# A change to a kernel

A Trainium2 kernel in Tile for eight cores. Each change is traced through the code before it is run; then its result is given, and at the end why.

## The inputs

From the reference program:

~~~python
D_MODEL = 2048
BATCH = 1
SEQ = 128
DEPTH = 1
DEC_BATCH = 1
DEC_SEQ = 512
PAST_LEN = 128
GRID_W = 64
N_HEADS = 8
QK_NOPE_DIM = 128
ROPE_DIM = 64
V_DIM = 128
KV_RANK = 256
ATTN_W = N_HEADS * V_DIM
CONV_W = D_MODEL - ATTN_W
CONV_K = 3
Q_COLS = N_HEADS * (QK_NOPE_DIM + ROPE_DIM)
IN_COLS = Q_COLS + KV_RANK + ROPE_DIM + 3 * CONV_W
D_FF = -(-8 * D_MODEL // (3 * 256)) * 256
Q_BLOCK = 128
ROPE_THETA = 10000.0
EPS = 1e-6
kernel_name = "hybrid_mla_shortconv_diffusion_step"
_drawn_inputs = setup_float32
def setup_float32(seed: int = 0) -> dict:
    key = jax.random.key(0)
    ks = jax.random.split(key, 24)
    f32 = jnp.float32
    def nrm(k, shape, s=1.0):
        return jax.random.normal(k, shape, f32) * s
    def gain(k, shape):
        return 1.0 + 0.05 * jax.random.normal(k, shape, f32)
    return {
        'x_prompt': nrm(ks[0], (BATCH, SEQ, D_MODEL)),
        'x_sample': nrm(ks[1], (DEC_BATCH, DEC_SEQ, D_MODEL)),
        'cache_ckv': nrm(ks[2], (DEC_BATCH, DEPTH, PAST_LEN, KV_RANK)),
        'cache_krope': nrm(ks[3], (DEC_BATCH, DEPTH, PAST_LEN, ROPE_DIM)),
        'c': nrm(ks[4], (DEC_BATCH, D_MODEL)),
        'c_ctx': nrm(ks[5], (D_MODEL,)),
        'w_ada': nrm(ks[6], (DEPTH, D_MODEL, 6 * D_MODEL), 0.5 * D_MODEL ** -0.5),
        'b_ada': nrm(ks[7], (DEPTH, 6 * D_MODEL), 0.02),
        'g_norm1': gain(ks[8], (DEPTH, D_MODEL)),
        'w_in': nrm(ks[9], (DEPTH, D_MODEL, IN_COLS), D_MODEL ** -0.5),
        'g_kv': gain(ks[10], (DEPTH, KV_RANK)),
        'w_uk': nrm(ks[11], (DEPTH, KV_RANK, N_HEADS, QK_NOPE_DIM), KV_RANK ** -0.5),
        'w_uv': nrm(ks[12], (DEPTH, KV_RANK, N_HEADS, V_DIM), KV_RANK ** -0.5),
        'w_conv': nrm(ks[13], (DEPTH, CONV_K, CONV_W), CONV_K ** -0.5),
        'g_attn_out': gain(ks[14], (DEPTH, ATTN_W)),
        'g_conv_out': gain(ks[15], (DEPTH, CONV_W)),
        'w_out': nrm(ks[16], (DEPTH, D_MODEL, D_MODEL), D_MODEL ** -0.5),
        'g_norm2': gain(ks[17], (DEPTH, D_MODEL)),
        'w_gate_up': nrm(ks[18], (DEPTH, D_MODEL, 2 * D_FF), D_MODEL ** -0.5),
        'w_down': nrm(ks[19], (DEPTH, D_FF, D_MODEL), D_FF ** -0.5),
        'g_final': gain(ks[20], (D_MODEL,)),
    }
def setup_float32(seed=0):
    import zlib
    import numpy as np
    out = dict(_drawn_inputs(seed))
    spreads = {}
    factors = {'cache_krope': 3.351, 'g_attn_out': 5.654, 'g_conv_out': 5.62, 'g_norm2': 4.099}
    for name, (base, spread) in spreads.items():
        noise = np.random.default_rng([zlib.crc32(name.encode()), seed]).standard_normal(out[name].shape)
        drawn = base * np.exp(spread * noise) if base else spread * noise
        out[name] = __import__('jax').numpy.asarray(drawn.astype(out[name].dtype))
    for name, factor in factors.items():
        out[name] = (out[name] * factor).astype(out[name].dtype)
    return out
def setup_inputs():
    return {k: jnp.asarray(v).astype(jnp.bfloat16) for k, v in setup_float32(0).items()}
~~~

## The kernel

This version passes the check below. Parts that the changes do not touch are left out, as marked.

~~~python
import numpy as np
import ml_dtypes
from concourse import mybir
import concourse.bass as bass
BF = mybir.dt.bfloat16
F32 = mybir.dt.float32
AF = mybir.ActivationFunctionType
ALU = mybir.AluOpType
AX = mybir.AxisListType
EPS = 1e-6
ALL8 = ("core_a", "core_b", "hbm")
GROUPS = [list(range(8))]
SCALE = float((128 + 64) ** -0.5)
def input_shard_spec():
    return {
        "x_sample": (None, ALL8, None),
        "x_prompt": (None, ALL8, None),
        "g_norm1": (None, ALL8),
        "g_norm2": (None, ALL8),
        "g_attn_out": (None, ALL8),
        "g_conv_out": (None, ALL8),
        "w_conv": (None, None, ALL8),
# ... lines 23 to 27 left out
def _constants():
    bf = ml_dtypes.bfloat16
    ident = np.eye(128, dtype=np.float32)
    rot = np.zeros((128, 3, 64), np.float32)
# ... lines 32 to 38 left out
    wide = np.zeros((128, 48), np.float32)
    for p in range(128):
        wide[p, 16 + p % 16] = 1.0
    selg = np.zeros((128, 2, 128), np.float32)
    for r in range(8):
        for g in range(2):
            selg[r * 2 + g, g, 16 * r:16 * r + 16] = 1.0
    cb = np.concatenate([ident, rot.reshape(128, 192), wide, selg.reshape(128, 256)], axis=1).astype(bf)
    rows = np.repeat(np.arange(8, dtype=np.float32), 64)
    cols = np.tile(np.arange(64, dtype=np.float32), 8)
    inv = (np.float32(10000.0) ** (-np.arange(16, dtype=np.float32) / np.float32(16))).astype(np.float32)
# ... lines 50 to 57 left out
def kernel(tc, ins, outs):
    nc = tc.nc
    PE, ACT, DVE, PL, SP = nc.tensor, nc.scalar, nc.vector, nc.gpsimd, nc.sync
# ... lines 61 to 63 left out
    def dep(inst, after):
        tc.add_manual_dep(inst.ins, after.ins.name,
                          mybir.DependencyInfo(mybir.DependencyClass.Sync, mybir.DependencyReason.DATA),
                          reason="pace")
    with tc.sbuf_pool(name="sb", bufs=1) as pool, \
# ... lines 69 to 71 left out
        def at(name, shape, dt, off):
            return pool.tile(shape, dt, name=name, offset=off)
        def nbytes(shape, dt):
            n = 1
            for s in shape[1:]:
                n *= s
            n *= 4 if dt == F32 else 2
            return (n + 63) // 64 * 64
        class Region:
            def __init__(self, size):
                self.base = top[0]
                self.size = size
                top[0] += size
                self.cur = 0
            def reset(self):
                self.cur = 0
            def __call__(self, name, shape, dt):
                t = at(name, shape, dt, self.base + self.cur)
                self.cur += nbytes(shape, dt)
                assert self.cur <= self.size, (name, self.cur, self.size)
                return t
        def big():
            return psb.tile([128, 1024], F32, name="big")
        def small(shape, dt):
            return pss.tile(shape, dt, name="small")
        R1 = Region(47104)
        R1b = Region(32768)
        R2 = Region(46 * 1024)
        RM = Region(20480)
        RY = Region(20608)
        RP = Region(212800 - top[0])
        cb = RP("cb", [128, 624], BF)
        ident = cb[:, 0:128]
        rotm = cb[:, 128:320].rearrange("p (a d) -> p a d", a=3)
        wide = cb[:, 320:368]
        selg = cb[:, 368:624].rearrange("p (g q) -> p g q", g=2)
        ones_c = RP("ones_c", [128, 1], BF)
        ones_h = RP("ones_h", [8, 128], BF)
        ones_d = RP("ones_d", [8, 128], BF)
        mhalf = RP("mhalf", [128, 1], F32)
        eps_t = RP("eps_t", [128, 1], F32)
        vecT = RP("vecT", [128, 21], F32)
        xr = RP("xr", [128, 2, 8, 80], BF)
        sgc = RP("sgc", [128, 32], F32)
        cT = RP("cT", [128, 2, 16], BF)
        blk = RP("blk", [128, 2, 2, 2], F32)
        modg = RP("modg", [128, 8, 8], F32)
        modT = RP("modT", [128, 3, 2, 2], F32)
        g2row = RP("g2row", [2, 256], BF)
        b2row = RP("b2row", [2, 256], BF)
        g2all = RP("g2all", [16, 256], BF)
        G2 = RP("G2", [128, 2, 256], F32)
        gF = RP("gF", [128, 256], BF)
        gkv = RP("gkv", [80, 256], BF)
        st = RP("st", [128, 64], F32)
        wo = RP("wo", [128, 16, 256], BF)
        x2 = RP("x2", [128, 2, 640], F32)
        X2o = RP("X2o", [128, 5, 256], BF)
        Rn = RP("Rn", [128, 640], F32)
        rowc = RP("rowc", [1, 640], BF)
        rowa = RP("rowa", [1, 640], BF)
        rowy = RP("rowy", [1, 640], BF)
        rg_c = RP("rg_c", [8, 640], BF)
        rg_a = RP("rg_a", [8, 640], BF)
        rg_y = RP("rg_y", [8, 640], BF)
        crow = RP("crow", [32, 128], BF)
        cg = RP("cg", [128, 8, 2, 80], BF)
        yl = [RP(f"yl{m}", [128, 642], BF) for m in range(2)]
        sqt = RP("sqt", [128, 640], BF)
        bias = RP("bias", [128, 8], F32)
# ... lines 142 to 144 left out
        ada1 = [R1(f"ada1_{a}", [128, 16, 256], BF) for a in range(2)]
        x_own = R1("x_own", [80, 2048], BF)
        xhat = R1("xhat", [80, 2048], BF)
        wckv = R1("wckv", [128, 16, 320], BF)
        wq = R1("wq", [128, 16, 256], BF)
        adaX = [ada1[0], ada1[1], at("ada_2", [128, 16, 256], BF, R1.base + 24576), at("ada_5", [128, 16, 256], BF, R1.base + 24576 + 10240)]
        ckT = at("ckT", [128, 2, 640], BF, R1.base + 16384 + 4096)
        hown = R1("hown", [128, 16, 80], BF)
        wcv = [R1b(f"wcv{i}", [128, 16, 128], BF) for i in range(3)]
        hg = [R1b(f"hg{i}", [128, 8, 4, 80], BF) for i in range(4)]
        mc = RM("mc", [128, 8, 640], BF)
# ... lines 156 to 158 left out
        rowsB = R2("rowsB", [7, 128], BF)
# ... lines 160 to 171 left out
        V = R2("V", [128, 6, 128], BF)
# ... lines 173 to 175 left out
        P = [R2(f"P{i}", [128, 640], BF) for i in range(5)]
        PT = R2("PT", [128, 5, 512], BF)
# ... lines 178 to 180 left out
        cvr = R2("cvr", [128, 640], BF)
        cvs = R2("cvs", [128, 640], BF)
# ... lines 183 to 186 left out
        yc = R2("yc", [128, 641], F32)
        pid = SP.partition_id()
        ACT.dma_start(out=x_own[0:64, :], in_=ins["x_sample"][0])
        ACT.dma_start(out=x_own[64:80, :], in_=ins["x_prompt"][0])
        ACT.dma_start(out=cb[:], in_=cb_d[:, :])
        ACT.dma_start(out=crow[0:16, :], in_=ins["c_ctx"].rearrange("(k p) -> k p", p=128))
        ACT.dma_start(out=crow[16:32, :], in_=ins["c"][0].rearrange("(k p) -> k p", p=128))
        ACT.preload_act_table_set("natural_log_exp_and_others")
        PL.memset(eps_t[:], EPS)
        PL.memset(mhalf[:], -0.5)
# ... lines 197 to 202 left out
        def ada_src(a, k0, k1):
            return ins["w_ada"][0, k0 * 128:k1 * 128, bass.ds(pid * 256 + a * 2048, 256)].rearrange("(k p) n -> p k n", p=128)
        GN1, BAD, GN2, GAT, GCV, WCV = 0, 2, 14, 16, 17, 18
# ... lines 206 to 213 left out
        def w_in_src(c0, n, dyn, k0=0, k1=16):
            c = bass.ds(pid * dyn + c0, n) if dyn else slice(c0, c0 + n)
            return ins["w_in"][0, k0 * 128:k1 * 128, c].rearrange("(k p) n -> p k n", p=128)
        def ld_wq(k0, k1):
            return SP.dma_start(out=wq[:, k0:k1, :], in_=w_in_src(0, 256, 192, k0, k1))
        ld_wq(0, 8)
        ld_wq(8, 12)
        def rsq(dst, src, tmp):
            n = src.shape[0]
            ACT.activation(tmp, src, AF.Ln, bias=eps_t[0:n, :])
            ACT.activation(dst, tmp, AF.Exp, scale=-0.5)
        def warm(n, cols=512):
            pw = small([128, 512], F32)
            for _ in range(n):
                PE.matmul(pw[:, 0:cols], lhsT=ident, rhs=cb[:, 0:cols], start=True, stop=True)
# ... lines 229 to 235 left out
        pt = small([128, 32], BF)
# ... lines 237 to 246 left out
        pm = big()
        pmv = pm[:].rearrange("p (m x) -> p m x", m=2)
        def ada_mm(a, h):
            for m in range(2):
                for k in range(8 * h, 8 * h + 8):
                    PE.matmul(pmv[:, m, 2 * a:2 * a + 2], lhsT=ada1[a][:, k, m * 128:(m + 1) * 128], rhs=cT[:, :, k],
                              start=(k == 0), stop=(k == 15))
# ... lines 254 to 260 left out
        pt = small([128, 14], BF)
        PE.transpose(pt[:], rowsA[:], ident[0:14, 0:14])
        DVE.tensor_copy(vecT[:, 0:14], pt[:])
        ada_mm(0, 0)
        ada_mm(0, 1)
        def bcol(a):
            return vecT[:, BAD:BAD + 12].rearrange("p (m a) -> p m a", m=2)[:, :, a].unsqueeze(2).broadcast_to([128, 2, 2])
        DVE.tensor_tensor(blk[:, :, 0, :], pmv[:, :, 2:4], bcol(1), ALU.add)
        DVE.scalar_tensor_tensor(blk[:, :, 0, :], blk[:, :, 0, :], 1.0,
                                 vecT[:, GN1:GN1 + 2].unsqueeze(2).broadcast_to([128, 2, 2]), ALU.add, ALU.mult)
        blk_done = DVE.tensor_tensor(blk[:, :, 1, :], pmv[:, :, 0:2], bcol(0), ALU.add)
        cc_cm = tc.collective(
            replica_groups=GROUPS, sems=16,
            shared_outs=[modg[:]] + [t[:] for t in hg] + [xr[:], cg[:], mc[:], ma[:], rg_c[:], rg_a[:], rg_y[:], g2all[:], X2o[:]]
            + [t[:] for t in yg])
        cc = cc_cm.__enter__()
        sem = iter(cc.sems)
        def send(out, in_, **kw):
            s = next(sem)
            n = cc.remote_dma_broadcast_einops(out, in_, remote_sem=s, **kw)
            cc.wait_inc(s, n, acquire=[out])
        send(modg[:], blk[:].rearrange("p m a g -> p (m a g)"), repeat="R p x -> S p R x")
        mv = modg[:].rearrange("p r (m a g) -> p (r m) a g", m=2, a=2)
        mods = []
        for c in range(4):
            n = 2 if c == 0 else 4
            for g, lo, hi in ((1, 0, 64), (0, 64, 80)):
                k = 4 * c
                hv = hown[:, k:k + n, lo:hi]
                DVE.tensor_tensor(hv, hv, mv[:, k:k + n, 0, g].unsqueeze(2).broadcast_to([128, n, hi - lo]), ALU.mult)
                last = DVE.tensor_tensor(hv, hv, mv[:, k:k + n, 1, g].unsqueeze(2).broadcast_to([128, n, hi - lo]), ALU.add)
                for k in range(4 * c + n, 4 * c + 4):
                    ACT.activation(hown[:, k, lo:hi], hown[:, k, lo:hi], AF.Identity, bias=mv[:, k, 1, g:g + 1], scale=mv[:, k, 0, g:g + 1])
            mods.append(last)
            send(hg[c][:], hown[:, 4 * c:4 * c + 4, :], repeat="R p k t -> S p R k t")
        dep(ld_wq(12, 16), mods[0])
        for h in range(2):
            dep(SP.dma_start(out=wckv[:, 8 * h:8 * h + 8, :], in_=w_in_src(1536, 320, 0, 8 * h, 8 * h + 8)), mods[3])
        for h in range(2):
            PL.tensor_copy(wq[:, 8 * h:8 * h + 8, 192:256], wckv[:, 8 * h:8 * h + 8, 256:320])
        def ld_conv(i, after=None):
            for h in range(2):
                d = SP.dma_start(out=wcv[i][:, 8 * h:8 * h + 8, :], in_=w_in_src(1856 + 1024 * i, 128, 128, 8 * h, 8 * h + 8))
                if after is not None:
                    dep(d, after)
        ld_conv(2)
        SP.dma_start(out=gkv[:], in_=ins["g_kv"][0:1, :].broadcast_to([80, 256]))
        SP.dma_start(out=cos_f[:], in_=cf_d[0:64, 0:1024])
        pt = small([128, 7], BF)
        PE.transpose(pt[:], rowsB[:], ident[0:7, 0:7])
        DVE.tensor_copy(vecT[:, 14:21], pt[:])
        def hs(k, prompt):
            t = hg[k // 4]
            return t[:, :, k % 4, 64:80] if prompt else t[:, :, k % 4, 0:64]
        def step(ps, w, c0, k):
            PE.matmul(ps[:, 0:512], lhsT=w[:, k, c0:c0 + 128], rhs=hs(k, 0), start=(k == 0), stop=(k == 15))
            return PE.matmul(ps[:, 512:640], lhsT=w[:, k, c0:c0 + 128], rhs=hs(k, 1), start=(k == 0), stop=(k == 15))
        def part(ps, w, k0, k1, c0=0):
            for k in range(k0, k1):
                last = step(ps, w, c0, k)
            return last
        warm(10)
        pq, pr = big(), big()
        part(pq, wq, 0, 4)
        warm(1)
        part(pq, wq, 4, 8)
        warm(6)
        part(pq, wq, 8, 12)
        warm(1)
        part(pq, wq, 12, 16)
        warm(4)
        part(pr, wq, 0, 8, 128)
        pr_last = part(pr, wq, 8, 16, 128)
        ACT.copy(qn[:], pq[:, 0:640])
        ACT.copy(tall[:], pr[:, 0:512])
        DVE.tensor_copy(qr[:, 512:640], pr[0:64, 512:640])
        DVE.tensor_copy(krT[:, 640:768], pr[64:128, 512:640])
        ld_conv(1, pr_last)
        SP.dma_start(out=ckc[:], in_=ins["cache_ckv"][0, 0])
        SP.dma_start(out=krc[:], in_=ins["cache_krope"][0, 0])
        SP.dma_start(out=wuk[:], in_=ins["w_uk"][0, :, 0, :].rearrange("(k p) n -> p k n", p=128))
        SP.dma_start(out=wuv[:], in_=ins["w_uv"][0, :, 0, :].rearrange("(k p) n -> p k n", p=128))
# ... lines 343 to 373 left out
        def ld_ada(a, buf, after):
            for h in range(2):
                dep(SP.dma_start(out=adaX[buf][:, 8 * h:8 * h + 8, :], in_=ada_src(a, 8 * h, 8 * h + 8)), after)
        ld_ada(2, 0, u_end)
        ld_ada(4, 1, u_end)
        def scores(i):
            s = big()
            if i < 4:
                q0, segs = i * 128, ((0, 512), (512, 640))
            else:
                q0, segs = 512, ((640, 768),)
            o = segs[0][0]
            for a, b in segs:
                PE.matmul(s[:, a - o:b - o], lhsT=qn[:, q0:q0 + 128], rhs=kT[:, a:b], start=True, stop=False)
                PE.matmul(s[:, a - o:b - o], lhsT=qr[:, q0:q0 + 128], rhs=krT[:, a:b], start=False, stop=True)
            n = segs[-1][1] - o
            c = 8 + 4 * i
            DVE.reduce_max(st[:, c:c + 1], s[:, 0:n], axis=AX.X)
            DVE.tensor_scalar(st[:, c + 1:c + 2], st[:, c:c + 1], -SCALE, None, ALU.mult)
            ACT.activation(P[i][:, 0:n], s[:, 0:n], AF.Exp, bias=st[:, c + 1:c + 2], scale=SCALE, accum_out=st[:, c + 2:c + 3])
            DVE.reciprocal(st[:, c + 3:c + 4], st[:, c + 2:c + 3])
            DVE.tensor_scalar(P[i][:, 0:n], P[i][:, 0:n], st[:, c + 3:c + 4], None, ALU.mult)
        def transp(i):
            if i < 4:
                pp = small([128, 5, 128], BF)
                for t in range(5):
                    PE.transpose(pp[:, t, :], P[i][:, t * 128:(t + 1) * 128], ident)
                ACT.copy(PT[:, :, i * 128:(i + 1) * 128], pp[:])
            else:
                pp = small([128, 128], BF)
                PE.transpose(pp[:], P[4][:, 0:128], ident)
                ACT.copy(PTp[:], pp[:])
# ... lines 406 to 430 left out
        g_end = part(pcg, wcv[1], 10, 16)
        transp(0)
        ld_ada(3, 2, g_mid)
        for h in range(2):
            dep(SP.dma_start(out=wo[:, 8 * h:8 * h + 8, :], in_=ins["w_out"][0, 1024 * h:1024 * h + 1024, :].rearrange("(k p) n -> p k n", p=128)), g_end)
        DVE.tensor_tensor(zp[:, 1:513], pcg[:, 0:512], us[:, 0:512], ALU.mult)
        DVE.tensor_tensor(zp[:, 514:642], pcg[:, 512:640], us[:, 512:640], ALU.mult)
        ACT.activation(yc[:], zp[:, 0:641], AF.Copy, scale=vecT[:, WCV:WCV + 1])
        DVE.scalar_tensor_tensor(yc[:], zp[:, 1:642], vecT[:, WCV + 1:WCV + 2], yc[:], ALU.mult, ALU.add)
        DVE.scalar_tensor_tensor(yc[:], zp[:, 2:643], vecT[:, WCV + 2:WCV + 3], yc[:], ALU.mult, ALU.add)
        def rowsum(row, sqs):
            pw = small([1, 512], F32)
            pw2 = small([1, 128], F32)
            for i, q in enumerate(sqs):
                PE.matmul(pw[:], lhsT=ones_c[:], rhs=q[:, 0:512], start=(i == 0), stop=(i == len(sqs) - 1))
                PE.matmul(pw2[:], lhsT=ones_c[:], rhs=q[:, 512:640], start=(i == 0), stop=(i == len(sqs) - 1))
            ACT.copy(row[:, 0:512], pw[:])
            return ACT.copy(row[:, 512:640], pw2[:])
        def ada_step(pm, n, k):
            for m in range(2):
                PE.matmul(pm[:, 512 * m:512 * m + 2], lhsT=adaX[n][:, k, m * 128:(m + 1) * 128], rhs=cT[:, :, k],
                          start=(k == 0), stop=(k == 15))
        def ada_fin(pm, n, a):
            return DVE.tensor_tensor(modT[:, n, :, :], pm[:].rearrange("p (m x) -> p m x", m=2)[:, :, 0:2], bcol(a), ALU.add)
        scores(2)
        pbg = big()
        part(pbg, wcv[0], 0, 6)
        transp(1)
        scores(3)
        part(pbg, wcv[0], 6, 12)
        transp(2)
        scores(4)
        b_end = part(pbg, wcv[0], 12, 16)
        DVE.tensor_tensor(cvr[:, 0:512], pbg[:, 0:512], yc[:, 0:512], ALU.mult)
        DVE.tensor_tensor(cvr[:, 512:640], pbg[:, 512:640], yc[:, 513:641], ALU.mult)
        cvs_ev = DVE.tensor_scalar(cvs[:], cvr[:], vecT[:, GCV:GCV + 1], None, ALU.mult)
        send(mc[:], cvs[:], repeat="R p t -> S p R t")
        transp(3)
        transp(4)
        pm = big()
        for k in range(16):
            ada_step(pm, 0, k)
        ada_fin(pm, 0, 2)
        ACT.activation(sqt[:], cvr[:], AF.Square)
        po = big()
        for t in range(5):
            PE.matmul(po[:, 0:512], lhsT=V[:, t, :], rhs=PT[:, t, :], start=(t == 0), stop=(t == 4))
        PE.matmul(po[:, 512:640], lhsT=V[:, 5, :], rhs=PTp[:], start=True, stop=True)
        oa_ev = DVE.tensor_scalar(oa[:], po[:, 0:640], vecT[:, GAT:GAT + 1], None, ALU.mult)
        send(ma[:], oa[:], repeat="R p t -> S p R t")
        ACT.activation(cvr[:], po[:, 0:640], AF.Square)
        pm = big()
        for k in range(16):
            ada_step(pm, 1, k)
            if k % 4 == 3:
                warm(1)
        ada_fin(pm, 1, 4)
        DVE.scalar_tensor_tensor(modT[:, 1, :, :], modT[:, 1, :, :], 1.0,
                                 vecT[:, GN2:GN2 + 2].unsqueeze(2).broadcast_to([128, 2, 2]), ALU.add, ALU.mult)
        rowsum(rowc, [sqt])
        send(rg_c[:], rowc[:], repeat="R p t -> S (R p) t")
        rowsum(rowa, [cvr])
        send(rg_a[:], rowa[:], repeat="R p t -> S (R p) t")
        pm = big()
        for k in range(16):
            ada_step(pm, 2, k)
            if k % 4 == 3:
                warm(1)
        ada3_done = ada_fin(pm, 2, 3)
        for m in range(2):
            DVE.tensor_copy(yl[m][:, 640:642], modT[:, 2, m, :])
        pc = small([128, 2, 128], BF)
        for r in range(2):
            PE.transpose(pc[:, r, :], ckT[:, r, 512:640], ident)
        DVE.tensor_copy(cn_out[:], pc[:].rearrange("p r n -> p (r n)"))
        pc = small([128, 64], BF)
        PE.transpose(pc[:], krT[:, 640:768], ident[0:64, 0:64])
        DVE.tensor_copy(kn_out[:], pc[:])
        R2.reset()
        Rb = R2("Rb", [128, 2, 640], F32)
        Tc = R2("Tc", [128, 2, 640], F32)
        Ty = R2("Ty", [128, 2, 640], F32)
        vv = R2("vv", [128, 640], F32)
        x2b = R2("x2b", [128, 2, 640], BF)
        X2t = R2("X2t", [128, 5, 256], BF)
        sqy = [R2(f"sqy{m}", [128, 640], BF) for m in range(2)]
        r2_ffn = R2.cur
        def rstd(dst, rg, ones):
            pb = big()
            PE.matmul(pb[:, 0:512], lhsT=ones[:], rhs=rg[:, 0:512], start=True, stop=True)
            PE.matmul(pb[:, 512:640], lhsT=ones[:], rhs=rg[:, 512:640], start=True, stop=True)
            rsq(dst, pb[:, 0:640], dst)
        def wout(ps, m, src, base, r0=0, r1=8):
            for r in range(r0, r1):
                w = wo[:, base + r, m * 128:(m + 1) * 128]
                PE.matmul(ps[:, 0:512], lhsT=w, rhs=src[:, r, 0:512], start=(r == 0), stop=(r == 7))
                PE.matmul(ps[:, 512:640], lhsT=w, rhs=src[:, r, 512:640], start=(r == 0), stop=(r == 7))
        groups = ((1, 0, 512), (0, 512, 640))
        def seg(ap, g):
            return ap.rearrange("p (r t) -> p r t", r=8)
        GR = [R2(f"GR{i}", [128, 640], F32) for i in range(2)]
        def conv_fin(m, pa):
            DVE.tensor_tensor(vv[:], pa[:, 0:640], Rb[:, 1, :], ALU.mult)
            for g, lo, hi in groups:
                xv = xr[:, m, :, 0:64] if g else xr[:, m, :, 64:80]
                DVE.scalar_tensor_tensor(seg(Tc[:, m, lo:hi], g), seg(vv[:, lo:hi], g), modT[:, 0, m, g:g + 1], xv, ALU.mult, ALU.add)
            for g, lo, hi in groups:
                DVE.tensor_scalar(Ty[:, m, lo:hi], Tc[:, m, lo:hi], modT[:, 1, m, g:g + 1], None, ALU.mult)
        def attn_fin(m, pa):
            DVE.tensor_tensor(vv[:], pa[:, 0:640], GR[1][:], ALU.mult)
            last = DVE.tensor_tensor(yl[m][:, 0:640], vv[:], Ty[:, m, :], ALU.add)
            send(yg[m][:], yl[m][:], repeat="R p t -> S p R t")
            DVE.tensor_tensor(vv[:], pa[:, 0:640], GR[0][:], ALU.mult)
            DVE.tensor_tensor(x2[:, m, :], vv[:], Tc[:, m, :], ALU.add)
            ACT.activation(sqy[m][:], x2[:, m, :], AF.Square)
            ACT.copy(x2b[:, m, :], x2[:, m, :])
            return last
        def gr_mk(m):
            for g, lo, hi in groups:
                ACT.activation(GR[0][:, lo:hi], Rb[:, 0, lo:hi], AF.Copy, scale=modT[:, 0, m, g:g + 1])
            for g, lo, hi in groups:
                ACT.activation(GR[1][:, lo:hi], GR[0][:, lo:hi], AF.Copy, scale=modT[:, 1, m, g:g + 1])
        pa = big()
        wout(pa, 0, mc, 8)
        rstd(Rb[:, 1, :], rg_c, ones_h)
        conv_fin(0, pa)
        warm(4)
        pa = big()
        wout(pa, 0, ma, 0, 0, 2)
        rstd(Rb[:, 0, :], rg_a, ones_h)
# ... lines 561 to 567 left out
        pa = big()
        wout(pa, 1, ma, 0)
        y_last = attn_fin(1, pa)
        warm(4)
        R1.reset()
        R1b.reset()
        guA = R1b("guA", [128, 16, 2, 256], BF)
        ada5 = R1b("ada5", [128, 16, 256], BF)
        wd4 = R1b("wd4", [128, 2048], BF)
        wd5 = R1b("wd5", [64, 2048], BF)
        wd03 = R1("wd03", [128, 4, 2048], BF)
        guB = R1("guB", [128, 16, 960], BF)
        wd = [wd03[:, t, :] for t in range(4)] + [wd4[:], wd5[:]]
        def gu_src(i, c0, n, k0, k1):
            return ins["w_gate_up"][0, k0 * 128:k1 * 128, bass.ds(pid * 704 + i * 5632 + c0, n)].rearrange("(k p) n -> p k n", p=128)
        for i in range(2):
            for h in range(2):
                dep(SP.dma_start(out=guA[:, 8 * h:8 * h + 8, i, :], in_=gu_src(i, 0, 256, 8 * h, 8 * h + 8)), y_first if i else oa_ev)
        SP.dma_start(out=bsel[:], in_=cf_d[:, 1024:1152])
        SP.dma_start(out=gF[:], in_=bass.AP(tensor=ins["g_final"], offset=0, ap=[[256, 8], [0, 16], [1, 256]]))
        SP.dma_start(out=b2row[:], in_=ins["b_ada"][0:1, bass.ds(pid * 256 + 5 * 2048, 256)].broadcast_to([2, 256]))
        SP.dma_start(out=outs[2][0, 0], in_=cn_out[:])
        SP.dma_start(out=outs[3][0, 0], in_=kn_out[:])
        def ld_guB(h, after):
            for i in range(2):
                dep(SP.dma_start(out=guB[:, 4 * h:4 * h + 4, 512 * i:512 * i + 448], in_=gu_src(i, 256, 448, 4 * h, 4 * h + 4)), after)
        RM.reset()
        act = RM("act", [128, 6, 640], BF)
        Sj = [RM(f"Sj{i}", [128, 2048], BF) for i in range(2)]
        tg = [R2(f"tg{i}", [128, 640], F32) for i in range(2)]
        tu = [R2(f"tu{i}", [128, 640], F32) for i in range(2)]
        sg = [R2(f"sg{i}", [128, 640], BF) for i in range(2)]
        def gu_w(kind, k, i):
            if kind == 2:
                return guB[:, k, 384:512]
            if i < 2:
                return guA[:, k, kind, i * 128:(i + 1) * 128]
            return guB[:, k, 512 * kind + (i - 2) * 128:512 * kind + (i - 1) * 128]
        def ffn_mm(ps, kind, i, m):
            for r in range(8):
                k = 2 * r + m
                w = gu_w(kind, k, i)
                s, e = (m == 0 and r == 0), (m == 1 and r == 7)
                PE.matmul(ps[:, 0:512], lhsT=w, rhs=yg[m][:, r, 0:512], start=s, stop=e)
                last = PE.matmul(ps[:, 512:642], lhsT=w, rhs=yg[m][:, r, 512:642], start=s, stop=e)
            return last
        def ffn_out(i, pg, pu, n):
            b = i % 2
            u0 = 128 - n
            DVE.tensor_tensor(tg[b][0:n, :], pg[0:n, 0:640], Rn[0:n, :], ALU.mult)
            DVE.tensor_copy(bias[0:n, 4 * b:4 * b + 2], pg[0:n, 640:642])
            DVE.tensor_copy(bias[0:n, 4 * b + 2:4 * b + 4], pu[u0:128, 640:642])
            for g, lo, hi in groups:
                ACT.activation(sg[b][0:n, lo:hi], tg[b][0:n, lo:hi], AF.Silu, bias=bias[0:n, 4 * b + g:4 * b + g + 1])
            DVE.tensor_tensor(tu[b][0:n, :], pu[u0:128, 0:640], Rn[u0:128, :], ALU.mult)
            for g, lo, hi in groups:
                DVE.scalar_tensor_tensor(act[0:n, i, lo:hi], tu[b][0:n, lo:hi], bias[0:n, 4 * b + 2 + g:4 * b + 3 + g],
                                         sg[b][0:n, lo:hi], ALU.add, ALU.mult)
        def rstd_y():
            for lo, hi in ((0, 512), (512, 640)):
                pb = small([128, hi - lo], F32)
                PE.matmul(pb[:], lhsT=ones_d[:], rhs=rg_y[:, lo:hi], start=True, stop=True)
                ACT.activation(Rn[:, lo:hi], pb[:], AF.Ln, bias=eps_t[:])
            ACT.activation(Rn[:], Rn[:], AF.Exp, scale=-0.5)
            ACT.preload_act_table_set("silu_and_others")
# ... lines 633 to 637 left out
        for h in range(4):
            ld_guB(h, rowy_ev)
        PL.tensor_copy(guB[:, :, 448:512], guB[:, :, 896:960])
        for h in range(2):
            SP.dma_start(out=ada5[:, 8 * h:8 * h + 8, :], in_=ada_src(5, 8 * h, 8 * h + 8))
        ffn_mm(pre[1], 1, 0, 0)
        ffn_mm(pre[0], 0, 0, 1)
        rstd_y()
        ffn_mm(pre[1], 1, 0, 1)
        ffn_out(0, pre[0], pre[1], 128)
        for j in range(5):
            px = small([128, 2, 128], BF)
            for m in range(2):
                PE.transpose(px[:, m, :], x2b[:, m, j * 128:(j + 1) * 128], ident)
            DVE.tensor_copy(X2t[:, j, :], px[:].rearrange("p m n -> p (m n)"))
        send(X2o[:], X2t[:], rearrange="R (S t) j n -> S (R t) j n")
        for i in range(1, 5):
            if i == 1:
                pgs = [pre[2], big()]
                ffn_mm(pgs[0], 0, 1, 1)
            else:
                pgs = [big(), big()]
                for m in range(2):
                    ffn_mm(pgs[0], 0, i, m)
            for m in range(2):
                f_last = ffn_mm(pgs[1], 1, i, m)
            ffn_out(i, pgs[0], pgs[1], 128)
            if i == 1:
                for t in range(6):
                    dep(SP.dma_start(out=wd[t], in_=ins["w_down"][0, t * 128:min(704, (t + 1) * 128), :]), f_last)
            if i == 2:
                pg = small([2, 256], F32)
                for k in range(16):
                    PE.matmul(pg[:], lhsT=cT[:, :, k], rhs=ada5[:, k, :], start=(k == 0), stop=(k == 15))
                DVE.tensor_tensor(g2row[:], pg[:], b2row[:], ALU.add)
                send(g2all[:], g2row[:], repeat="R p n -> S (R p) n")
            if i == 3:
                for g in range(2):
                    pg = small([128, 256], F32)
                    PE.matmul(pg[:], lhsT=selg[0:16, g, :], rhs=g2all[:], start=True, stop=True)
                    ACT.copy(G2[:, g, :], pg[:])
        p5 = big()
        for m in range(2):
            ffn_mm(p5, 2, 5, m)
        ffn_out(5, p5, p5, 64)
        cc_cm.__exit__(None, None, None)
        Gj = [at(f"Gj{j}", [128, 2048], BF, R1b.base + 4096 * j) for j in range(5)]
        Yj = [at(f"Yj{j}", [128, 8, 256], BF, R1.base + 16384 + 4096 * j) for j in range(5)]
        zt = [at(f"zt{i}", [128, 256], F32, R2.base + i * 1024) for i in range(2)]
        zs = [at(f"zs{i}", [128, 256], F32, R2.base + 2048 + i * 1024) for i in range(2)]
        yo = [at(f"yo{i}", [128, 256], BF, R2.base + 4096 + i * 512) for i in range(2)]
        cc_cm = tc.collective(replica_groups=GROUPS, sems=15, shared_outs=[t[:] for t in Gj] + [t[:] for t in Yj])
        cc = cc_cm.__enter__()
        sem = iter(cc.sems)
        def down(j, h):
            pd = big()
            for t in range(6):
                l = act[:, t, j * 128:(j + 1) * 128] if t < 5 else act[0:64, 5, j * 128:(j + 1) * 128]
                for n in range(2):
                    c0 = h * 1024 + n * 512
                    w = wd[t][:, c0:c0 + 512]
                    PE.matmul(pd[:, n * 512:(n + 1) * 512], lhsT=l, rhs=w, start=(t == 0), stop=(t == 5))
            c0 = h * 1024
            ACT.copy(Sj[j % 2][:, c0:c0 + 512], pd[:, 0:512])
            DVE.tensor_copy(Sj[j % 2][:, c0 + 512:c0 + 1024], pd[:, 512:1024])
            send(Gj[j][:, c0:c0 + 1024], Sj[j % 2][:, c0:c0 + 1024], rearrange="R (S t) n -> S (R t) n")
        def fin_a(j):
            b = j % 2
            pz = small([128, 256], F32)
            for b in range(2):
                for q in range(4):
                    c = 2 * q + b
                    PE.matmul(pz[32 * q:32 * q + 32, :], lhsT=wide[:, 16 * (1 - b):16 * (1 - b) + 32], rhs=Gj[j][:, c * 256:(c + 1) * 256],
                              start=(b == 0), stop=(b == 1), tile_position=(0, 32 * q))
            b = j % 2
            g = 1 if j < 4 else 0
            DVE.tensor_tensor(zt[b][:], pz[:], G2[:, g, :], ALU.mult)
            DVE.tensor_tensor(zt[b][:], zt[b][:], X2o[:, j, :], ALU.add)
            ACT.activation(zs[b][:], zt[b][:], AF.Square, accum_out=st[:, 32 + j:33 + j])
        def fin_b(j):
            b = j % 2
            pq = small([128, 1], F32)
            PE.matmul(pq[:], lhsT=bsel[:], rhs=st[:, 32 + j:33 + j], start=True, stop=True)
            DVE.tensor_scalar(st[:, 40 + j:41 + j], pq[:], EPS, None, ALU.add)
            PL.tensor_tensor(st[:, 48 + j:49 + j], st[:, 40 + j:41 + j], mhalf[:], ALU.pow)
            DVE.scalar_tensor_tensor(yo[b][:], zt[b][:], st[:, 48 + j:49 + j], gF[:], ALU.mult, ALU.mult)
            send(Yj[j][:], yo[b][:], repeat="R (c t) n -> S (R t) c n", sizes={"c": 8})
            dst = outs[1][0, j * 128:(j + 1) * 128, :] if j < 4 else outs[0][0]
            SP.dma_start(out=dst, in_=Yj[j][:].rearrange("p c n -> p (c n)"))
# ... lines 727 to 737 left out
~~~

## The check

Each version is built for the chip and then run in the instruction-level simulator with its race detector on. The run must end, and the outputs must be finite and agree with the reference within bounds. A version can fail by a data race, a semaphore race, a deadlock, NaN or inf, wrong values, a read of memory that it has not written, or a refusal by the build. The simulator fills memory that was never written with NaN and refuses most reads of bytes that still belong to an earlier tile. Tile gives a tile its slot at its first write; tiles of one tag take their slots in the order in which the code first writes them, while other ready work may be reordered; a deadlock over slots is found when the kernel is built. The race detector takes semaphore waits and drains, with what follows from them, as order. Queue order serves between TensorE's matmuls and transposes, except in the row-tile case below; on another engine it does not order a compute instruction's write after an earlier compute instruction's read, whatever the distance. It also counts as data races, when nothing orders them, two engines on one PSUM bank and 32-partition quadrant, reads included; two matmuls from different row tiles of one tiling mode into one bank and quadrant; and two Pool instructions in which different Q7 cores both read or both write the same 16 partitions, the cores being counted from each operand's start partition. A wait on an engine's compute instruction covers its earlier compute instructions. Most reads of SBUF or PSUM bytes last written under another tensor's name are refused, padding included.

## Change 1, to the kernel above

~~~diff
--- before.py
+++ after.py
@@ -39,11 +39,12 @@
     wide = np.zeros((128, 48), np.float32)
     for p in range(128):
         wide[p, 16 + p % 16] = 1.0
-    selg = np.zeros((128, 2, 128), np.float32)
+    selg = np.zeros((128, 2, 2, 128), np.float32)
     for r in range(8):
-        for g in range(2):
-            selg[r * 2 + g, g, 16 * r:16 * r + 16] = 1.0
-    cb = np.concatenate([ident, rot.reshape(128, 192), wide, selg.reshape(128, 256)], axis=1).astype(bf)
+        for m in range(2):
+            for g in range(2):
+                selg[r * 4 + m * 2 + g, g, m, 16 * r:16 * r + 16] = 1.0
+    cb = np.concatenate([ident, rot.reshape(128, 192), wide, selg.reshape(128, 512)], axis=1).astype(bf)
     rows = np.repeat(np.arange(8, dtype=np.float32), 64)
     cols = np.tile(np.arange(64, dtype=np.float32), 8)
     inv = (np.float32(10000.0) ** (-np.arange(16, dtype=np.float32) / np.float32(16))).astype(np.float32)
@@ -100,11 +101,11 @@
         RM = Region(20480)
         RY = Region(20608)
         RP = Region(212800 - top[0])
-        cb = RP("cb", [128, 624], BF)
+        cb = RP("cb", [128, 880], BF)
         ident = cb[:, 0:128]
         rotm = cb[:, 128:320].rearrange("p (a d) -> p a d", a=3)
         wide = cb[:, 320:368]
-        selg = cb[:, 368:624].rearrange("p (g q) -> p g q", g=2)
+        selg = cb[:, 368:880].rearrange("p (g m q) -> p g m q", g=2, m=2)
         ones_c = RP("ones_c", [128, 1], BF)
         ones_h = RP("ones_h", [8, 128], BF)
         ones_d = RP("ones_d", [8, 128], BF)
@@ -117,9 +118,9 @@
         blk = RP("blk", [128, 2, 2, 2], F32)
         modg = RP("modg", [128, 8, 8], F32)
         modT = RP("modT", [128, 3, 2, 2], F32)
-        g2row = RP("g2row", [2, 256], BF)
-        b2row = RP("b2row", [2, 256], BF)
-        g2all = RP("g2all", [16, 256], BF)
+        g2c = RP("g2c", [128, 4], BF)
+        g2row = RP("g2row", [4, 128], BF)
+        g2all = RP("g2all", [32, 128], BF)
         G2 = RP("G2", [128, 2, 256], F32)
         gF = RP("gF", [128, 256], BF)
         gkv = RP("gkv", [80, 256], BF)
@@ -147,7 +148,7 @@
         xhat = R1("xhat", [80, 2048], BF)
         wckv = R1("wckv", [128, 16, 320], BF)
         wq = R1("wq", [128, 16, 256], BF)
-        adaX = [ada1[0], ada1[1], at("ada_2", [128, 16, 256], BF, R1.base + 24576), at("ada_5", [128, 16, 256], BF, R1.base + 24576 + 10240)]
+        adaX = [ada1[0], ada1[1], at("ada_2", [128, 16, 256], BF, R1.base + 24576), at("ada_5", [128, 16, 256], BF, R1b.base)]
         ckT = at("ckT", [128, 2, 640], BF, R1.base + 16384 + 4096)
         hown = R1("hown", [128, 16, 80], BF)
         wcv = [R1b(f"wcv{i}", [128, 16, 128], BF) for i in range(3)]
@@ -189,8 +190,8 @@
         ACT.dma_start(out=x_own[0:64, :], in_=ins["x_sample"][0])
         ACT.dma_start(out=x_own[64:80, :], in_=ins["x_prompt"][0])
         ACT.dma_start(out=cb[:], in_=cb_d[:, :])
-        ACT.dma_start(out=crow[0:16, :], in_=ins["c_ctx"].rearrange("(k p) -> k p", p=128))
-        ACT.dma_start(out=crow[16:32, :], in_=ins["c"][0].rearrange("(k p) -> k p", p=128))
+        PL.dma_start(out=crow[0:16, :], in_=ins["c_ctx"].rearrange("(k p) -> k p", p=128))
+        PL.dma_start(out=crow[16:32, :], in_=ins["c"][0].rearrange("(k p) -> k p", p=128))
         ACT.preload_act_table_set("natural_log_exp_and_others")
         PL.memset(eps_t[:], EPS)
         PL.memset(mhalf[:], -0.5)
@@ -263,6 +264,7 @@
         DVE.tensor_copy(vecT[:, 0:14], pt[:])
         ada_mm(0, 0)
         ada_mm(0, 1)
+        warm(16)
         def bcol(a):
             return vecT[:, BAD:BAD + 12].rearrange("p (m a) -> p m a", m=2)[:, :, a].unsqueeze(2).broadcast_to([128, 2, 2])
         DVE.tensor_tensor(blk[:, :, 0, :], pmv[:, :, 2:4], bcol(1), ALU.add)
@@ -283,19 +285,19 @@
         mv = modg[:].rearrange("p r (m a g) -> p (r m) a g", m=2, a=2)
         mods = []
         for c in range(4):
-            n = 2 if c == 0 else 4
+            n = 4
             for g, lo, hi in ((1, 0, 64), (0, 64, 80)):
                 k = 4 * c
                 hv = hown[:, k:k + n, lo:hi]
                 DVE.tensor_tensor(hv, hv, mv[:, k:k + n, 0, g].unsqueeze(2).broadcast_to([128, n, hi - lo]), ALU.mult)
                 last = DVE.tensor_tensor(hv, hv, mv[:, k:k + n, 1, g].unsqueeze(2).broadcast_to([128, n, hi - lo]), ALU.add)
-                for k in range(4 * c + n, 4 * c + 4):
-                    ACT.activation(hown[:, k, lo:hi], hown[:, k, lo:hi], AF.Identity, bias=mv[:, k, 1, g:g + 1], scale=mv[:, k, 0, g:g + 1])
             mods.append(last)
             send(hg[c][:], hown[:, 4 * c:4 * c + 4, :], repeat="R p k t -> S p R k t")
+        def ld_wckv(h, after):
+            dep(SP.dma_start(out=wckv[:, 8 * h:8 * h + 8, :], in_=w_in_src(1536, 320, 0, 8 * h, 8 * h + 8)), after)
+        ld_wckv(0, blk_done)
         dep(ld_wq(12, 16), mods[0])
-        for h in range(2):
-            dep(SP.dma_start(out=wckv[:, 8 * h:8 * h + 8, :], in_=w_in_src(1536, 320, 0, 8 * h, 8 * h + 8)), mods[3])
+        ld_wckv(1, mods[2])
         for h in range(2):
             PL.tensor_copy(wq[:, 8 * h:8 * h + 8, 192:256], wckv[:, 8 * h:8 * h + 8, 256:320])
         def ld_conv(i, after=None):
@@ -306,9 +308,6 @@
         ld_conv(2)
         SP.dma_start(out=gkv[:], in_=ins["g_kv"][0:1, :].broadcast_to([80, 256]))
         SP.dma_start(out=cos_f[:], in_=cf_d[0:64, 0:1024])
-        pt = small([128, 7], BF)
-        PE.transpose(pt[:], rowsB[:], ident[0:7, 0:7])
-        DVE.tensor_copy(vecT[:, 14:21], pt[:])
         def hs(k, prompt):
             t = hg[k // 4]
             return t[:, :, k % 4, 64:80] if prompt else t[:, :, k % 4, 0:64]
@@ -319,18 +318,15 @@
             for k in range(k0, k1):
                 last = step(ps, w, c0, k)
             return last
-        warm(10)
         pq, pr = big(), big()
-        part(pq, wq, 0, 4)
-        warm(1)
-        part(pq, wq, 4, 8)
-        warm(6)
-        part(pq, wq, 8, 12)
-        warm(1)
+        for c in range(3):
+            part(pq, wq, 4 * c, 4 * c + 4)
+            part(pr, wq, 4 * c, 4 * c + 4, 128)
         part(pq, wq, 12, 16)
-        warm(4)
-        part(pr, wq, 0, 8, 128)
-        pr_last = part(pr, wq, 8, 16, 128)
+        pr_last = part(pr, wq, 12, 16, 128)
+        pt = small([128, 7], BF)
+        PE.transpose(pt[:], rowsB[:], ident[0:7, 0:7])
+        DVE.tensor_copy(vecT[:, 14:21], pt[:])
         ACT.copy(qn[:], pq[:, 0:640])
         ACT.copy(tall[:], pr[:, 0:512])
         DVE.tensor_copy(qr[:, 512:640], pr[0:64, 512:640])
@@ -431,8 +427,10 @@
         g_end = part(pcg, wcv[1], 10, 16)
         transp(0)
         ld_ada(3, 2, g_mid)
+        ld_ada5 = lambda: ld_ada(5, 3, g_end)
         for h in range(2):
             dep(SP.dma_start(out=wo[:, 8 * h:8 * h + 8, :], in_=ins["w_out"][0, 1024 * h:1024 * h + 1024, :].rearrange("(k p) n -> p k n", p=128)), g_end)
+        ld_ada5()
         DVE.tensor_tensor(zp[:, 1:513], pcg[:, 0:512], us[:, 0:512], ALU.mult)
         DVE.tensor_tensor(zp[:, 514:642], pcg[:, 512:640], us[:, 512:640], ALU.mult)
         ACT.activation(yc[:], zp[:, 0:641], AF.Copy, scale=vecT[:, WCV:WCV + 1])
@@ -454,23 +452,20 @@
             return DVE.tensor_tensor(modT[:, n, :, :], pm[:].rearrange("p (m x) -> p m x", m=2)[:, :, 0:2], bcol(a), ALU.add)
         scores(2)
         pbg = big()
-        part(pbg, wcv[0], 0, 6)
+        part(pbg, wcv[0], 0, 4)
         transp(1)
         scores(3)
-        part(pbg, wcv[0], 6, 12)
+        part(pbg, wcv[0], 4, 7)
         transp(2)
         scores(4)
-        b_end = part(pbg, wcv[0], 12, 16)
+        b_end = part(pbg, wcv[0], 7, 16)
+        DVE.scalar_tensor_tensor(cvs[:, 0:512], pbg[:, 0:512], vecT[:, GCV:GCV + 1], yc[:, 0:512], ALU.mult, ALU.mult)
+        cvs_ev = DVE.scalar_tensor_tensor(cvs[:, 512:640], pbg[:, 512:640], vecT[:, GCV:GCV + 1], yc[:, 513:641], ALU.mult, ALU.mult)
+        send(mc[:], cvs[:], repeat="R p t -> S p R t")
         DVE.tensor_tensor(cvr[:, 0:512], pbg[:, 0:512], yc[:, 0:512], ALU.mult)
         DVE.tensor_tensor(cvr[:, 512:640], pbg[:, 512:640], yc[:, 513:641], ALU.mult)
-        cvs_ev = DVE.tensor_scalar(cvs[:], cvr[:], vecT[:, GCV:GCV + 1], None, ALU.mult)
-        send(mc[:], cvs[:], repeat="R p t -> S p R t")
         transp(3)
         transp(4)
-        pm = big()
-        for k in range(16):
-            ada_step(pm, 0, k)
-        ada_fin(pm, 0, 2)
         ACT.activation(sqt[:], cvr[:], AF.Square)
         po = big()
         for t in range(5):
@@ -478,27 +473,22 @@
         PE.matmul(po[:, 512:640], lhsT=V[:, 5, :], rhs=PTp[:], start=True, stop=True)
         oa_ev = DVE.tensor_scalar(oa[:], po[:, 0:640], vecT[:, GAT:GAT + 1], None, ALU.mult)
         send(ma[:], oa[:], repeat="R p t -> S p R t")
+        pm = big()
+        for k in range(16):
+            ada_step(pm, 0, k)
+        ada_fin(pm, 0, 2)
+        rowsum(rowc, [sqt])
+        send(rg_c[:], rowc[:], repeat="R p t -> S (R p) t")
         ACT.activation(cvr[:], po[:, 0:640], AF.Square)
+        warm(2)
         pm = big()
         for k in range(16):
             ada_step(pm, 1, k)
-            if k % 4 == 3:
-                warm(1)
         ada_fin(pm, 1, 4)
         DVE.scalar_tensor_tensor(modT[:, 1, :, :], modT[:, 1, :, :], 1.0,
                                  vecT[:, GN2:GN2 + 2].unsqueeze(2).broadcast_to([128, 2, 2]), ALU.add, ALU.mult)
-        rowsum(rowc, [sqt])
-        send(rg_c[:], rowc[:], repeat="R p t -> S (R p) t")
         rowsum(rowa, [cvr])
         send(rg_a[:], rowa[:], repeat="R p t -> S (R p) t")
-        pm = big()
-        for k in range(16):
-            ada_step(pm, 2, k)
-            if k % 4 == 3:
-                warm(1)
-        ada3_done = ada_fin(pm, 2, 3)
-        for m in range(2):
-            DVE.tensor_copy(yl[m][:, 640:642], modT[:, 2, m, :])
         pc = small([128, 2, 128], BF)
         for r in range(2):
             PE.transpose(pc[:, r, :], ckT[:, r, 512:640], ident)
@@ -506,6 +496,7 @@
         pc = small([128, 64], BF)
         PE.transpose(pc[:], krT[:, 640:768], ident[0:64, 0:64])
         DVE.tensor_copy(kn_out[:], pc[:])
+        warm(2)
         R2.reset()
         Rb = R2("Rb", [128, 2, 640], F32)
         Tc = R2("Tc", [128, 2, 640], F32)
@@ -554,7 +545,13 @@
         wout(pa, 0, mc, 8)
         rstd(Rb[:, 1, :], rg_c, ones_h)
         conv_fin(0, pa)
-        warm(4)
+        pm = big()
+        for k in range(16):
+            ada_step(pm, 2, k)
+        ada_fin(pm, 2, 3)
+        for m in range(2):
+            DVE.tensor_copy(yl[m][:, 640:642], modT[:, 2, m, :])
+        warm(1)
         pa = big()
         wout(pa, 0, ma, 0, 0, 2)
         rstd(Rb[:, 0, :], rg_a, ones_h)
@@ -568,16 +565,23 @@
         pa = big()
         wout(pa, 1, ma, 0)
         y_last = attn_fin(1, pa)
-        warm(4)
+        pm = big()
+        for k in range(16):
+            ada_step(pm, 3, k)
+        DVE.tensor_tensor(g2c[:].rearrange("p (m g) -> p m g", m=2), pm[:].rearrange("p (m x) -> p m x", m=2)[:, :, 0:2], bcol(5), ALU.add)
+        pt = small([4, 128], BF)
+        PE.transpose(pt[:], g2c[:], ident)
+        DVE.tensor_copy(g2row[:], pt[:])
+        send(g2all[:], g2row[:], repeat="R p n -> S (R p) n")
         R1.reset()
         R1b.reset()
         guA = R1b("guA", [128, 16, 2, 256], BF)
-        ada5 = R1b("ada5", [128, 16, 256], BF)
+        R1b.cur = 24576
         wd4 = R1b("wd4", [128, 2048], BF)
-        wd5 = R1b("wd5", [64, 2048], BF)
+        wd5 = R1b("wd5", [128, 2, 512], BF)
         wd03 = R1("wd03", [128, 4, 2048], BF)
         guB = R1("guB", [128, 16, 960], BF)
-        wd = [wd03[:, t, :] for t in range(4)] + [wd4[:], wd5[:]]
+        wd = [wd03[:, t, :] for t in range(4)] + [wd4[:]]
         def gu_src(i, c0, n, k0, k1):
             return ins["w_gate_up"][0, k0 * 128:k1 * 128, bass.ds(pid * 704 + i * 5632 + c0, n)].rearrange("(k p) n -> p k n", p=128)
         for i in range(2):
@@ -585,7 +589,6 @@
                 dep(SP.dma_start(out=guA[:, 8 * h:8 * h + 8, i, :], in_=gu_src(i, 0, 256, 8 * h, 8 * h + 8)), y_first if i else oa_ev)
         SP.dma_start(out=bsel[:], in_=cf_d[:, 1024:1152])
         SP.dma_start(out=gF[:], in_=bass.AP(tensor=ins["g_final"], offset=0, ap=[[256, 8], [0, 16], [1, 256]]))
-        SP.dma_start(out=b2row[:], in_=ins["b_ada"][0:1, bass.ds(pid * 256 + 5 * 2048, 256)].broadcast_to([2, 256]))
         SP.dma_start(out=outs[2][0, 0], in_=cn_out[:])
         SP.dma_start(out=outs[3][0, 0], in_=kn_out[:])
         def ld_guB(h, after):
@@ -593,7 +596,6 @@
                 dep(SP.dma_start(out=guB[:, 4 * h:4 * h + 4, 512 * i:512 * i + 448], in_=gu_src(i, 256, 448, 4 * h, 4 * h + 4)), after)
         RM.reset()
         act = RM("act", [128, 6, 640], BF)
-        Sj = [RM(f"Sj{i}", [128, 2048], BF) for i in range(2)]
         tg = [R2(f"tg{i}", [128, 640], F32) for i in range(2)]
         tu = [R2(f"tu{i}", [128, 640], F32) for i in range(2)]
         sg = [R2(f"sg{i}", [128, 640], BF) for i in range(2)]
@@ -638,19 +640,16 @@
         for h in range(4):
             ld_guB(h, rowy_ev)
         PL.tensor_copy(guB[:, :, 448:512], guB[:, :, 896:960])
-        for h in range(2):
-            SP.dma_start(out=ada5[:, 8 * h:8 * h + 8, :], in_=ada_src(5, 8 * h, 8 * h + 8))
         ffn_mm(pre[1], 1, 0, 0)
         ffn_mm(pre[0], 0, 0, 1)
         rstd_y()
         ffn_mm(pre[1], 1, 0, 1)
         ffn_out(0, pre[0], pre[1], 128)
-        for j in range(5):
+        def x2o(j):
             px = small([128, 2, 128], BF)
             for m in range(2):
                 PE.transpose(px[:, m, :], x2b[:, m, j * 128:(j + 1) * 128], ident)
             DVE.tensor_copy(X2t[:, j, :], px[:].rearrange("p m n -> p (m n)"))
-        send(X2o[:], X2t[:], rearrange="R (S t) j n -> S (R t) j n")
         for i in range(1, 5):
             if i == 1:
                 pgs = [pre[2], big()]
@@ -659,48 +658,69 @@
                 pgs = [big(), big()]
                 for m in range(2):
                     ffn_mm(pgs[0], 0, i, m)
+            x2o(i - 1)
+            if i == 4:
+                x2o(4)
+                send(X2o[:], X2t[:], rearrange="R (S t) j n -> S (R t) j n")
             for m in range(2):
                 f_last = ffn_mm(pgs[1], 1, i, m)
             ffn_out(i, pgs[0], pgs[1], 128)
             if i == 1:
-                for t in range(6):
-                    dep(SP.dma_start(out=wd[t], in_=ins["w_down"][0, t * 128:min(704, (t + 1) * 128), :]), f_last)
-            if i == 2:
-                pg = small([2, 256], F32)
-                for k in range(16):
-                    PE.matmul(pg[:], lhsT=cT[:, :, k], rhs=ada5[:, k, :], start=(k == 0), stop=(k == 15))
-                DVE.tensor_tensor(g2row[:], pg[:], b2row[:], ALU.add)
-                send(g2all[:], g2row[:], repeat="R p n -> S (R p) n")
+                for t in range(5):
+                    dep(SP.dma_start(out=wd[t], in_=ins["w_down"][0, t * 128:(t + 1) * 128, :]), f_last)
+                for n in range(2):
+                    SP.dma_start(out=wd5[64 * n:64 * n + 64, :, :],
+                                 in_=ins["w_down"][0, 640:704, :].rearrange("p (h n q) -> n p h q", h=2, n=2)[n])
             if i == 3:
                 for g in range(2):
                     pg = small([128, 256], F32)
-                    PE.matmul(pg[:], lhsT=selg[0:16, g, :], rhs=g2all[:], start=True, stop=True)
+                    for m in range(2):
+                        PE.matmul(pg[:, 128 * m:128 * m + 128], lhsT=selg[0:32, g, m, :], rhs=g2all[:], start=True, stop=True)
                     ACT.copy(G2[:, g, :], pg[:])
         p5 = big()
         for m in range(2):
             ffn_mm(p5, 2, 5, m)
         ffn_out(5, p5, p5, 64)
+        DVE.tensor_copy(act[64:128, 5, :], act[0:64, 5, :])
+        ACT.preload_act_table_set("natural_log_exp_and_others")
         cc_cm.__exit__(None, None, None)
         Gj = [at(f"Gj{j}", [128, 2048], BF, R1b.base + 4096 * j) for j in range(5)]
         Yj = [at(f"Yj{j}", [128, 8, 256], BF, R1.base + 16384 + 4096 * j) for j in range(5)]
+        RY.reset()
+        Sj = [RY(f"Sj{j}", [128, 2048], BF) for j in range(5)]
         zt = [at(f"zt{i}", [128, 256], F32, R2.base + i * 1024) for i in range(2)]
         zs = [at(f"zs{i}", [128, 256], F32, R2.base + 2048 + i * 1024) for i in range(2)]
         yo = [at(f"yo{i}", [128, 256], BF, R2.base + 4096 + i * 512) for i in range(2)]
-        cc_cm = tc.collective(replica_groups=GROUPS, sems=15, shared_outs=[t[:] for t in Gj] + [t[:] for t in Yj])
+        cc_cm = tc.collective(replica_groups=GROUPS, sems=16, shared_outs=[t[:] for t in Gj] + [t[:] for t in Yj])
         cc = cc_cm.__enter__()
         sem = iter(cc.sems)
         def down(j, h):
             pd = big()
-            for t in range(6):
-                l = act[:, t, j * 128:(j + 1) * 128] if t < 5 else act[0:64, 5, j * 128:(j + 1) * 128]
+            def pair(first):
                 for n in range(2):
+                    PE.matmul(pd[:, n * 512:(n + 1) * 512], lhsT=act[64 * n:64 * n + 64, 5, j * 128:(j + 1) * 128],
+                              rhs=wd5[64 * n:64 * n + 64, h, :], start=first, stop=not first, tile_position=(64 * n, 0))
+            if j > 0:
+                pair(True)
+            for n in range(2):
+                for t in range(5):
                     c0 = h * 1024 + n * 512
-                    w = wd[t][:, c0:c0 + 512]
-                    PE.matmul(pd[:, n * 512:(n + 1) * 512], lhsT=l, rhs=w, start=(t == 0), stop=(t == 5))
+                    PE.matmul(pd[:, n * 512:(n + 1) * 512], lhsT=act[:, t, j * 128:(j + 1) * 128], rhs=wd[t][:, c0:c0 + 512],
+                              start=(t == 0 and j == 0), stop=(t == 4 and j > 0))
+            if j == 0:
+                pair(False)
             c0 = h * 1024
-            ACT.copy(Sj[j % 2][:, c0:c0 + 512], pd[:, 0:512])
-            DVE.tensor_copy(Sj[j % 2][:, c0 + 512:c0 + 1024], pd[:, 512:1024])
-            send(Gj[j][:, c0:c0 + 1024], Sj[j % 2][:, c0:c0 + 1024], rearrange="R (S t) n -> S (R t) n")
+            S = Sj[j]
+            if (j, h) == (4, 1):
+                for n in range(2):
+                    c = c0 + n * 512
+                    ACT.copy(S[:, c:c + 256], pd[:, n * 512:n * 512 + 256])
+                    DVE.tensor_copy(S[:, c + 256:c + 512], pd[:, n * 512 + 256:n * 512 + 512])
+                    send(Gj[j][:, c:c + 512], S[:, c:c + 512], rearrange="R (S t) n -> S (R t) n")
+            else:
+                ACT.copy(S[:, c0:c0 + 512], pd[:, 0:512])
+                DVE.tensor_copy(S[:, c0 + 512:c0 + 1024], pd[:, 512:1024])
+                send(Gj[j][:, c0:c0 + 1024], S[:, c0:c0 + 1024], rearrange="R (S t) n -> S (R t) n")
         def fin_a(j):
             b = j % 2
             pz = small([128, 256], F32)
@@ -718,8 +738,7 @@
             b = j % 2
             pq = small([128, 1], F32)
             PE.matmul(pq[:], lhsT=bsel[:], rhs=st[:, 32 + j:33 + j], start=True, stop=True)
-            DVE.tensor_scalar(st[:, 40 + j:41 + j], pq[:], EPS, None, ALU.add)
-            PL.tensor_tensor(st[:, 48 + j:49 + j], st[:, 40 + j:41 + j], mhalf[:], ALU.pow)
+            rsq(st[:, 48 + j:49 + j], pq[:], st[:, 40 + j:41 + j])
             DVE.scalar_tensor_tensor(yo[b][:], zt[b][:], st[:, 48 + j:49 + j], gF[:], ALU.mult, ALU.mult)
             send(Yj[j][:], yo[b][:], repeat="R (c t) n -> S (R t) c n", sizes={"c": 8})
             dst = outs[1][0, j * 128:(j + 1) * 128, :] if j < 4 else outs[0][0]
~~~

### Trace

1. Hunks, in order.
   - selg becomes [128,2,2,128] and cb grows 624 to 880 columns.
   - g2row, b2row and g2all give way to g2c [128,4], g2row [4,128], g2all [32,128].
   - ada_5 moves to `R1b.base`.
   - The crow loads go to Pool, and `warm(16)` is added.
   - hown modulation is all on DVE, and the wckv loads get earlier pacing.
   - pq and pr interleave by k, and the rowsB transpose moves later.
   - `ld_ada5()` is added, pbg is cut 4/7/16, and cvs comes straight from PSUM.
   - The ada steps and rowsums move; ada 5 uses buffer 3, a transpose and an early send.
   - wd5 is [128,2,512], the X2t transposes are spread, G2 takes two matmuls per g, and act rows 64:128 are copied.
   - Sj is five tiles in RY, the second collective has 16 sems, `down` uses row pairs, the last send is split, and fin_b uses rsq.

2. Space in RP. cb adds 512 bytes and g2c 64. g2row falls 512 to 256, b2row drops 512, g2all falls 512 to 256. The net is -448, so RP shrinks. The array width is 128+192+48+512 = 880, equal to the tile. The declaration of `cb_d` is left out.

3. selg against g2all. The g2c view "p (m g)" puts (m,g) in column 2m+g. After transpose the sender's row is 2m+g, and "(R p)" with p=4 gives row 4r+2m+g. selg sets row `r * 4 + m * 2 + g` for output partitions 16r to 16r+15. First: r=0,m=0,g=0, row 0. Middle: r=3,m=1,g=0, row 14. Last: r=7,m=1,g=1, row 31. `selg[0:32, ...]` covers them all. The m=1 matmul starts with first_mm in the bank already holding m=0. The Trainium skill's PSUM page says that clears bits, not data, and m=0 has no later accumulation. The columns are disjoint, so G2 is right.

4. Where does ada_5 land? wcv tiles are 16·128·2 = 4096 bytes each, so wcv0 is 0..4096 and wcv1 4096..8192. ada_5 is 8192 bytes and covers both. `ld_ada5()` stands before `part(pbg, wcv[0], 0, 4)`, and its named dependency is only g_end, the last read of wcv1. Would it overwrite wcv0? ada_5 is a separate tile; it gets its bytes at its first write, and the release of wcv0 depends on every accessor, including the three pbg parts. The DMA is therefore held until b_end.

5. Can that hold close a cycle? pbg needs wcv0, hg, and PSUM slots freed by scores and transposes; none needs ada_5. The wcv0 load is in a left-out part, but no load stands between `ld_ada5()` and pbg, so it precedes. Later printed SP loads such as guA come after y work. guA (0..16384) also covers ada_5, and so waits for ada step 3, which follows `y_last` and needs no guA. No cycle is seen.

6. hown and wq. With n=4, trip c=0 covers k 0..3 and c=3 covers 12..15; both groups are written before each hg send. pr for k 0..3 needs wq columns 192:256, copied by Pool from wckv half 0. That load waits for blk_done, and half 1 waits for mods[2]; neither producer waits on PE's pr. The copies come after all ld_wq calls in the code. vecT 14:21 is now written after pr_last; its printed readers (GAT, GCV, WCV) come later.

7. Attention tail. cvs uses PSUM, a scalar and yc: one PSUM tensor input, legal. cvr is then written, squared to sqt, and reused for po's square; Tile tracks these. yl columns 640:642 are written after ada step 2, ahead of `wout(pa, 0, ma, 0, 0, 2)` and the yg sends. ada3_done disappears; no printed line uses it, and the left-out ones cannot be judged.

8. R1b after reset: guA 16384 bytes, cur set to 24576, wd4 to 28672, wd5 2048 to 30720, below 32768. Gj ends at 20480, clear of wd4. Five Sj take 20480 of RY's 20608. They lie over yg, whose local readers finish with p5; the release orders the first Sj write.

9. wd5. "p (h n q) -> n p h q" with h=2, n=2 puts column h·1024+n·512+q at partition 64n+p, index [h,q]. That equals `c0 = h * 1024 + n * 512` in `down`. act[64:128,5] is written by DVE from act[0:64,5] after ffn_out(5), before any pair reads it.

10. `down` accumulation. j=0: t=0 starts, t=4 does not stop, the pair stops. j=2: the pair starts, t=4 stops. j=4: the same. Each bank gets one start and eleven half-or-full contributions at most; precisely, five full and one half-height matmul. (Correction: six per bank, not eleven.)

11. Row tiles in `down`. n=0 is rows 0..63 into the first bank of pd, n=1 rows 64..127 into the second. big is 4096 bytes, two banks, so the two row tiles never share a bank inside a pd, or across pds if slots are bank-aligned pairs. Does a (64,0) matmul then conflict with the full-height one in the same bank? The full-height matmul is of another tiling mode and uses the same rows, so the collision named for different row tiles of one mode does not apply. The Trainium skill's TensorE page says matmuls start and end in program order. The detector's treatment of full height against (64,0) remains the least certain point.

12. Last split evacuation: ACT reads columns 0..255 and DVE 256..511 of one bank, for n=0 and n=1. The PSUM page counts read against read as a collision. Tile's bank tracker serialises any same-bank pair of two engines in one tensor, so this closes at some cost in time.

13. Semaphores. Second collective: nine whole sends (j,h), two for the split, five Yj: 16, as declared. In the first, g2all and X2o only change place, identically on every core; each send still takes its own semaphore.

14. fin_b. `rsq` reads pq from PSUM on ACT with eps_t over 128 partitions: Ln into st 40+j, Exp with scale -0.5 into st 48+j, giving (x+eps)^-0.5. The columns are disjoint from 32..36. The preload follows the last Silu and names the set with Ln and Exp.

15. X2t: i=1..4 fills j=0..3, and i=4 also fills j=4 before the send. All five are written. Each px is drained by DVE, so the small tag keeps moving.

16. Weighing: no step reaches a failure. The riskiest new access is the ada_5 load over live wcv0, closed by slot release after `b_end = part(pbg, wcv[0], 7, 16)`; next is the row pair, closed by `pd[:, n * 512:(n + 1) * 512]` giving each row tile its own bank. The forecast is a pass.

Verdict before the run: it passes the check (chance of passing: 75 in 100).

### Result

The version passed the check.

## Why change 1 passed

A near version deadlocked:

~~~text
concourse.bass_interp.DeadlockException: Deadlock detected!
Tile Gj4_1567 (needed by I-1584, InstRemoteDMABroadcastHostgenTriggerAnt from kernel.py::694) is waiting for a slot of tag 'offset=63488 bytes=4096 bufs=1 align_bytes=32' of pool 'sb' (bufs=1); all of that tag's slots are held by wd4_1067.
If the tiles on a line above must be live at the same time, raise bufs= for their tag or give some of them another tag.
If tiles on the same bytes must be live at the same time, give one of them other bytes, for example with offset= or a larger ring window.
[cut]
~~~

From that version to this one:

~~~diff
--- before.py
+++ after.py
@@ -577,4 +577,5 @@
         R1b.reset()
         guA = R1b("guA", [128, 16, 2, 256], BF)
+        R1b.cur = 24576
         wd4 = R1b("wd4", [128, 2048], BF)
         wd5 = R1b("wd5", [128, 2, 512], BF)
~~~

The change removes the `ada5` tile, whose 8192 bytes lay between `guA` and `wd4`, so `wd4` would slide down. `guA` fills 0 to 16384 of R1b. The line `R1b.cur = 24576` keeps `wd4` at 24576 to 28672, where it stood before. `Gj4` is placed at `R1b.base + 4096 * j`, that is 16384 to 20480, so it never meets `wd4`.

The near version lacks only that line. There `wd4` starts at 16384, on exactly the bytes of `Gj4`. The message agrees: the tag is `offset=63488 bytes=4096`, which is 47104 + 16384 if R1 begins at offset 0 (its starting offset is in left-out lines) and R1b lies directly behind R1's 47104 bytes, and the slot is held by `wd4_1067`. `wd5` would have been at 20480, just clear.

The instruction that needs `Gj4`'s slot, at `kernel.py::694` of the near version, is the opening of the second collective, which lists `Gj4` in `shared_outs`; it stands ahead of every `down`, and each `down(j, h)` must still read `wd[4]`; a tile's release depends on all of its accessors. The message shows the build could not resolve that wait. Why the remaining reads cannot go ahead is not printed: the calls of `down` are left out and the message is cut.

The deciding rule, that tiles on the same bytes cannot both be live, comes from the message.

The trace in hindsight. The forecast was right. Step 8 decided it: it places `wd4` from 24576 and ends `Gj` at 20480, and both recount correctly. Step 16 ranked the `ada_5` load over `wcv0` as the riskiest access instead; the near version's run shows that the `wd4` and `Gj4` placement was fragile. Step 10 corrects its own count of eleven to six, and step 6 leaves `GN2` (columns 14 and 15) out of the readers of vecT 14:21; its printed reader also comes later.

The result settles for the checker the doubt of step 11, full-height matmuls against a (64,0) matmul in one bank, and the doubt of step 5 about a slot cycle. It settles nothing for the chip. Step 8's claim that the Sj lie over `yg` rests on left-out lines, as does step 5's placing of the `wcv0` load.

To carry over. When a tile is removed from a bump-allocated region, recompute the offsets of the tiles behind it against every tile placed at a fixed offset there, and check that no two that share bytes must be live together.
